# Start of the projection phase: bank of the last x transpose, order of the first two tiles and the modulation products, and extra warm-up matmuls

A Trainium2 kernel in raw Bass, reviewed for correctness before it was run.

## The reference

~~~python
import functools
import jax, jax.numpy as jnp
from jax import lax
import numpy as np
D_MODEL = 1024
BATCH = 1
SEQ = 512
DEPTH = 1
DEC_BATCH = 8
DEC_SEQ = 1
PAST_LEN = 256
PAGE_SIZE = 128
HEAD_DIM = 64
N_HEADS_A = 8
N_HEADS_B = 8
N_IDX_HEADS = 8
IDX_DIM = 64
TOPK_MAX = 256
D_FF = 4 * D_MODEL
Q_BLOCK = 128
FORGET_BIAS = 2.0
EPS = 1e-6
MASK_VALUE = -1e30
WIDTH_A = N_HEADS_A * HEAD_DIM
WIDTH_B = N_HEADS_B * HEAD_DIM
IN_SIZES = (WIDTH_A, WIDTH_A, WIDTH_A, WIDTH_B, WIDTH_B, WIDTH_B, N_IDX_HEADS * IDX_DIM, IDX_DIM, N_IDX_HEADS, N_HEADS_B, D_MODEL, D_MODEL)
D_IN = 3 * WIDTH_A + 3 * WIDTH_B + N_IDX_HEADS * IDX_DIM + IDX_DIM + N_IDX_HEADS + N_HEADS_B + 2 * D_MODEL
kernel_name = 'hybrid_dsa_fox_decode_step'
def rms_norm(x, g):
    xf = x.astype(jnp.float32)
    y = xf * lax.rsqrt(jnp.mean(xf * xf, axis=-1, keepdims=True) + EPS)
    return (y * g.astype(jnp.float32)).astype(x.dtype)
def topk_count(n_keys):
    return max(1, min(TOPK_MAX, n_keys // 4))
def alibi_slopes():
    return jnp.exp2(-8.0 * jnp.arange(1, N_HEADS_A + 1, dtype=jnp.float32) / N_HEADS_A)
def take_rows(a, idx):
    return jax.vmap(lambda ab, ib: ab[ib])(a, idx)
def project(h, w_in, b_forget, g_qa, g_ka, g_qb, g_kb):
    B, T, _ = h.shape
    z = h @ w_in
    cuts = [int(i) for i in np.cumsum(IN_SIZES)[:-1]]
    qa, ka, va, qb, kb, vb, qi, ki, wi, fl, ga, gb = jnp.split(z, cuts, axis=-1)
    heads = lambda a, n: a.reshape(B, T, n, HEAD_DIM)
    qa = rms_norm(heads(qa, N_HEADS_A), g_qa)
    ka = rms_norm(heads(ka, N_HEADS_A), g_ka)
    va = heads(va, N_HEADS_A)
    qb = rms_norm(heads(qb, N_HEADS_B), g_qb)
    kb = rms_norm(heads(kb, N_HEADS_B), g_kb)
    vb = heads(vb, N_HEADS_B)
    qi = qi.reshape(B, T, N_IDX_HEADS, IDX_DIM)
    wi = wi * (N_IDX_HEADS ** -0.5)
    logf = jax.nn.log_sigmoid((fl + b_forget).astype(jnp.float32)).astype(h.dtype)
    return qa, ka, va, qb, kb, vb, qi, ki, wi, logf, ga, gb
def index_scores(qi, wi, ki, qpos, kpos):
    s = jnp.einsum('bthd,bsd->bths', qi, ki).astype(jnp.float32) * (IDX_DIM ** -0.5)
    s = jnp.einsum('bths,bth->bts', jax.nn.relu(s), wi.astype(jnp.float32))
    return jnp.where(kpos[None, None, :] <= qpos[None, :, None], s, MASK_VALUE)
def sparse_attend(q, k_sel, v_sel, qpos, sel):
    logits = jnp.einsum('bthd,btkhd->bhtk', q, k_sel).astype(jnp.float32) * (HEAD_DIM ** -0.5)
    dist = (qpos[None, :, None] - sel).astype(jnp.float32)
    logits = logits - alibi_slopes()[None, :, None, None] * dist[:, None]
    logits = jnp.where((dist >= 0)[:, None], logits, MASK_VALUE)
    p = jax.nn.softmax(logits, axis=-1).astype(v_sel.dtype)
    return jnp.einsum('bhtk,btkhd->bthd', p, v_sel)
def forget_attend(q, k, v, Fq, Fk, qpos, kpos):
    logits = jnp.einsum('bthd,bshd->bhts', q, k).astype(jnp.float32) * (HEAD_DIM ** -0.5)
    logits = logits + (jnp.transpose(Fq, (0, 2, 1))[:, :, :, None] - jnp.transpose(Fk, (0, 2, 1))[:, :, None, :])
    logits = jnp.where((kpos[None, :] <= qpos[:, None])[None, None], logits, MASK_VALUE)
    p = jax.nn.softmax(logits, axis=-1).astype(v.dtype)
    return jnp.einsum('bhts,bshd->bthd', p, v)
def prompt_mix(qa, ka, va, qb, kb, vb, qi, ki, wi, logf):
    B, S = qa.shape[:2]
    n_blk = S // Q_BLOCK
    k_top = topk_count(S)
    pos = jnp.arange(S)
    F = jnp.cumsum(logf.astype(jnp.float32), axis=1)
    def blocks(a):
        return jnp.moveaxis(a.reshape(B, n_blk, Q_BLOCK, *a.shape[2:]), 1, 0)
    def one_block(args):
        qa_b, qi_b, wi_b, qb_b, F_b, qpos = args
        scores = index_scores(qi_b, wi_b, ki, qpos, pos)
        _, sel = lax.top_k(scores, k_top)
        oa_b = sparse_attend(qa_b, take_rows(ka, sel), take_rows(va, sel), qpos, sel)
        ob_b = forget_attend(qb_b, kb, vb, F_b, F, qpos, pos)
        return oa_b, ob_b
    oa, ob = lax.map(one_block, (blocks(qa), blocks(qi), blocks(wi), blocks(qb), blocks(F), pos.reshape(n_blk, Q_BLOCK)))
    unblock = lambda a: jnp.moveaxis(a, 0, 1).reshape(B, S, *a.shape[3:])
    return unblock(oa), unblock(ob)
def sample_mix(layer, cache_k_a, cache_v_a, cache_k_idx, cache_k_b, cache_v_b, cache_logf_b, page_table,
               qa, ka, va, qb, kb, vb, qi, ki, wi, logf):
    DB, T = qa.shape[:2]
    page = cache_k_a.shape[2]
    past = page_table.shape[1] * page
    L = past + T
    qpos = past + jnp.arange(T)
    kpos = jnp.arange(L)
    def paged_rows(pool):
        return pool[layer, page_table].reshape(DB, past, *pool.shape[3:])
    def gather_selected(pool, new, sel):
        in_past = sel < past
        ps = jnp.minimum(sel, past - 1)
        phys = jax.vmap(lambda pt, i: pt[i])(page_table, ps // page)
        rows_past = pool[layer, phys, ps % page]
        rows_new = take_rows(new, jnp.clip(sel - past, 0, T - 1))
        return jnp.where(in_past[..., None, None], rows_past, rows_new)
    ki_all = jnp.concatenate([paged_rows(cache_k_idx), ki], axis=1)
    scores = index_scores(qi, wi, ki_all, qpos, kpos)
    _, sel = lax.top_k(scores, topk_count(L))
    oa = sparse_attend(qa, gather_selected(cache_k_a, ka, sel), gather_selected(cache_v_a, va, sel), qpos, sel)
    kb_all = jnp.concatenate([paged_rows(cache_k_b), kb], axis=1)
    vb_all = jnp.concatenate([paged_rows(cache_v_b), vb], axis=1)
    F = jnp.cumsum(jnp.concatenate([paged_rows(cache_logf_b), logf], axis=1).astype(jnp.float32), axis=1)
    ob = forget_attend(qb, kb_all, vb_all, F[:, past:], F, qpos, kpos)
    return oa, ob
def run_layer(x, c, mix, w_ada, b_ada, g_norm1, w_in, b_forget, g_qa, g_ka, g_qb, g_kb,
              w_o_a, w_o_b, w_out, g_norm2, w_up, w_down):
    B, T, _ = x.shape
    mod = (jax.nn.silu(c) @ w_ada + b_ada)[:, None, :]
    shift1, scale1, gate1, shift2, scale2, gate2 = jnp.split(mod, 6, axis=-1)
    h = rms_norm(x, g_norm1) * (1.0 + scale1) + shift1
    qa, ka, va, qb, kb, vb, qi, ki, wi, logf, ga, gb = project(h, w_in, b_forget, g_qa, g_ka, g_qb, g_kb)
    oa, ob = mix(qa, ka, va, qb, kb, vb, qi, ki, wi, logf)
    merged = (jax.nn.sigmoid(ga) * (oa.reshape(B, T, WIDTH_A) @ w_o_a)
              + jax.nn.sigmoid(gb) * (ob.reshape(B, T, WIDTH_B) @ w_o_b))
    x = x + gate1 * (merged @ w_out)
    h2 = rms_norm(x, g_norm2) * (1.0 + scale2) + shift2
    x = x + gate2 * (jnp.square(jax.nn.relu(h2 @ w_up)) @ w_down)
    return x, (ka, va, ki, kb, vb, logf)
def setup_inputs(seed: int = 0) -> dict:
    key = jax.random.key(seed)
    ks = jax.random.split(key, 32)
    n_pages = PAST_LEN // PAGE_SIZE
    n_pool = (5 * DEC_BATCH * n_pages) // 4
    f32 = jnp.float32
    nrm = lambda k, shape, s=1.0: (s * jax.random.normal(k, shape)).astype(f32)
    gain = lambda k, shape: (1.0 + 0.05 * jax.random.normal(k, shape)).astype(f32)
    x_prompt = nrm(ks[0], (BATCH, SEQ, D_MODEL))
    x_sample = nrm(ks[1], (DEC_BATCH, DEC_SEQ, D_MODEL))
    cache_k_a = nrm(ks[2], (DEPTH, n_pool, PAGE_SIZE, N_HEADS_A, HEAD_DIM))
    cache_v_a = nrm(ks[3], (DEPTH, n_pool, PAGE_SIZE, N_HEADS_A, HEAD_DIM))
    cache_k_idx = nrm(ks[4], (DEPTH, n_pool, PAGE_SIZE, IDX_DIM))
    cache_k_b = nrm(ks[5], (DEPTH, n_pool, PAGE_SIZE, N_HEADS_B, HEAD_DIM))
    cache_v_b = nrm(ks[6], (DEPTH, n_pool, PAGE_SIZE, N_HEADS_B, HEAD_DIM))
    cache_logf_b = jax.nn.log_sigmoid(FORGET_BIAS + jax.random.normal(ks[7], (DEPTH, n_pool, PAGE_SIZE, N_HEADS_B))).astype(f32)
    page_table = jax.random.permutation(ks[8], n_pool)[:DEC_BATCH * n_pages].reshape(DEC_BATCH, n_pages).astype(jnp.int32)
    c_prompt = nrm(ks[9], (BATCH, D_MODEL))
    c_sample = nrm(ks[10], (DEC_BATCH, D_MODEL))
    w_ada = nrm(ks[11], (DEPTH, D_MODEL, 6 * D_MODEL), 0.5 * D_MODEL ** -0.5)
    b_ada = nrm(ks[12], (DEPTH, 6 * D_MODEL), 0.02)
    g_norm1 = gain(ks[13], (DEPTH, D_MODEL))
    w_in = nrm(ks[14], (DEPTH, D_MODEL, D_IN), D_MODEL ** -0.5)
    b_forget = (FORGET_BIAS + 0.1 * jax.random.normal(ks[15], (DEPTH, N_HEADS_B))).astype(f32)
    g_qa = gain(ks[16], (DEPTH, HEAD_DIM))
    g_ka = gain(ks[17], (DEPTH, HEAD_DIM))
    g_qb = gain(ks[18], (DEPTH, HEAD_DIM))
    g_kb = gain(ks[19], (DEPTH, HEAD_DIM))
    w_o_a = nrm(ks[20], (DEPTH, WIDTH_A, D_MODEL), WIDTH_A ** -0.5)
    w_o_b = nrm(ks[21], (DEPTH, WIDTH_B, D_MODEL), WIDTH_B ** -0.5)
    w_out = nrm(ks[22], (DEPTH, D_MODEL, D_MODEL), D_MODEL ** -0.5)
    g_norm2 = gain(ks[23], (DEPTH, D_MODEL))
    w_up = nrm(ks[24], (DEPTH, D_MODEL, D_FF), D_MODEL ** -0.5)
    w_down = nrm(ks[25], (DEPTH, D_FF, D_MODEL), D_FF ** -0.5)
    return {'x_prompt': x_prompt, 'x_sample': x_sample,
            'cache_k_a': cache_k_a, 'cache_v_a': cache_v_a, 'cache_k_idx': cache_k_idx,
            'cache_k_b': cache_k_b, 'cache_v_b': cache_v_b, 'cache_logf_b': cache_logf_b,
            'page_table': page_table, 'c_prompt': c_prompt, 'c_sample': c_sample,
            'w_ada': w_ada, 'b_ada': b_ada, 'g_norm1': g_norm1, 'w_in': w_in, 'b_forget': b_forget,
            'g_qa': g_qa, 'g_ka': g_ka, 'g_qb': g_qb, 'g_kb': g_kb,
            'w_o_a': w_o_a, 'w_o_b': w_o_b, 'w_out': w_out,
            'g_norm2': g_norm2, 'w_up': w_up, 'w_down': w_down}
def reference(x_prompt, x_sample, cache_k_a, cache_v_a, cache_k_idx, cache_k_b, cache_v_b, cache_logf_b,
              page_table, c_prompt, c_sample, w_ada, b_ada, g_norm1, w_in, b_forget, g_qa, g_ka, g_qb, g_kb,
              w_o_a, w_o_b, w_out, g_norm2, w_up, w_down):
    y_p, y_s = x_prompt, x_sample
    states_p, states_s = [], []
    for l in range(DEPTH):
        lw = (w_ada[l], b_ada[l], g_norm1[l], w_in[l], b_forget[l], g_qa[l], g_ka[l], g_qb[l], g_kb[l],
              w_o_a[l], w_o_b[l], w_out[l], g_norm2[l], w_up[l], w_down[l])
        y_p, st_p = run_layer(y_p, c_prompt, prompt_mix, *lw)
        mix_s = functools.partial(sample_mix, l, cache_k_a, cache_v_a, cache_k_idx, cache_k_b, cache_v_b,
                                  cache_logf_b, page_table)
        y_s, st_s = run_layer(y_s, c_sample, mix_s, *lw)
        states_p.append(st_p)
        states_s.append(st_s)
    k_a_p, v_a_p, k_idx_p, k_b_p, v_b_p, logf_p = (jnp.stack(s) for s in zip(*states_p))
    k_a_s, v_a_s, k_idx_s, k_b_s, v_b_s, logf_s = (jnp.stack(s) for s in zip(*states_s))
    return (y_p, y_s, k_a_p, v_a_p, k_idx_p, k_b_p, v_b_p, logf_p, k_a_s, v_a_s, k_idx_s, k_b_s, v_b_s, logf_s)
_drawn_inputs = setup_inputs
def setup_inputs(seed=0):
    import zlib
    import numpy as np
    out = dict(_drawn_inputs(seed))
    spreads = {}
    factors = {'cache_logf_b': 3.36, 'g_qa': 8.0, 'g_qb': 27.516, 'g_norm2': 2.673}
    for name, (base, spread) in spreads.items():
        noise = np.random.default_rng([zlib.crc32(name.encode()), seed]).standard_normal(out[name].shape)
        drawn = base * np.exp(spread * noise) if base else spread * noise
        out[name] = __import__('jax').numpy.asarray(drawn.astype(out[name].dtype))
    for name, factor in factors.items():
        out[name] = (out[name] * factor).astype(out[name].dtype)
    return out
~~~

## The kernel before

This version passed the check below.

Parts that the change does not touch are left out, as marked.

~~~python
from contextlib import ExitStack
import numpy as np
import concourse.bass as bass
from concourse import mybir
ALU = mybir.AluOpType
ACT = mybir.ActivationFunctionType
F32 = mybir.dt.float32
F32R = mybir.dt.float32r
I32 = mybir.dt.int32
AX_X = mybir.AxisListType.X
P = 128
DM = 1024
SEQ = 512
NS = 8
T = SEQ + NS
HALF = T // 2
H = 8
HD = 64
NCH = DM // P
QB = SEQ // P
PAGE = 128
NPAGE = 2
PAST = PAGE * NPAGE
L = PAST + 1
TOPK_P = 128
TOPK_S = L // 4
EPS = 1e-6
MASK = -1e30
TAKEN = -3e38
QK_SCALE = HD ** -0.5
SLOPES = [2.0 ** (-8.0 * (h + 1) / H) for h in range(H)]
QA, KA, VA, QBC, KBC, VBC, QI, KI, WI, FL, GA, GB = np.cumsum(
    [0, 512, 512, 512, 512, 512, 512, 512, 64, 8, 8, 1024]).tolist()
N_PAIRS = 8
T_SMALL, T_QI = 0, 1
T_PAIR = T_QI + 4
SLOTS = 8
HALVES_AT = [0, 1, 2, 3, 5, 7]
FIRST_HALF_AT = [4, 6]
T_GATE = T_PAIR + 3 * N_PAIRS
T_WO = T_GATE + 2 * NCH
T_MLP = T_WO + 2 * NCH
RAW = 4
SPL = 2
ADA_BLOCKS = 4
ADA_ORDER = [0, 2, 1, 3] + list(range(4, 12))
ADA_AT = [(p, s) for p in range(6) for s in range(0 if p in (1, 4) else 2, 4)]
N_H = NCH + 2
ROW_FL = 96
SHIFT2, SCALE2 = 24, 32
SIDE = [(1, 6), (1, 7), (2, 6), (2, 7),
# ... lines 52 to 54 left out
N_UNITS_S = 2 * NS
POOL_KEYS = [0, 1, 2, 3, 4, 5, 6, 7]
DVE_KEYS = [8, 9, 10, 11, 12, 13, 14, 15]
POOL_KEYS_AT = [(6, 5), (6, 7), (7, 0), (7, 2), (7, 3), (7, 5), (7, 6), (8, 0)]
DVE_KEYS_AT = [(8, 7), (9, 0), (9, 1), (9, 2), (9, 3)]
SUMS_AT = [(6, 7), (7, 0), (7, 1), (7, 3), (7, 4), (7, 6), (7, 7), (8, 1), (9, 0), (9, 0), (9, 1), (9, 2), (9, 3)]
PAGES_AT = [(6, 2), (6, 2), (6, 2), (7, 0), (7, 1), (7, 2), (7, 4), (7, 5), (7, 7), (8, 0), (8, 2), (8, 7), (8, 7), (9, 1), (9, 3)]
QUERY_AT = [(6, 3), (6, 3), (6, 6), (7, 0), (7, 1), (7, 3), (7, 4), (7, 6), (8, 4), (8, 4), (8, 7), (8, 7), (9, 1), (9, 1), (9, 3)]
INDEX_PAGES_AT = [(0, n // 2) for n in range(16)]
BATCHES_AT = [10, 11, 13, 14]
# ... lines 65 to 82 left out
def landed_value(i):
    return 16 * sum(dma_count(j) for j in range(i % RAW, i + 1, RAW))
def par(i):
    if i < T_GATE + 4:
        return int(i == T_QI)
# ... lines 88 to 90 left out
def layer(nc, a):
    ctx = ExitStack()
    with ctx:
        def sem(name):
            return ctx.enter_context(nc.semaphore(name))
# ... lines 96 to 244 left out
        bank = [ctx.enter_context(nc.psum_tensor(f"bank{i}", [P, SEQ], F32)) for i in range(8)]
        negf_d = nc.dram_tensor("negf_d", (H, SEQ), F32).ap()
        q_d = nc.dram_tensor("q_d", (2, NS, SEQ), F32).ap()
        wi_d = nc.dram_tensor("wi_d", (NS, H), F32).ap()
# ... lines 249 to 269 left out
        xt_act = sem("xt_act")
        xt_dve = sem("xt_dve")
        sq_ready = sem("sq_ready")
        sq_used = sem("sq_used")
# ... lines 274 to 281 left out
        mod_done = sem("mod_done")
        mod_row_ready = sem("mod_row_ready")
        mod_turned = sem("mod_turned")
        mod_ready = sem("mod_ready")
        nf_ready = sem("nf_ready")
        h_hi_ready = sem("h_hi_ready")
        h_lo_ready = sem("h_lo_ready")
        hi_ready = sem("hi_ready")
        lo_ready = sem("lo_ready")
        proj_done = sem("proj_done")
        act_evac = sem("act_evac")
# ... lines 293 to 378 left out
        def tile_dmas(i):
            dst = raw[:, i % RAW]
            if i == T_SMALL:
                return [(dst[:, :, 0:GA - KI], w_in_v[:, :, KI:GA])]
            if i < T_PAIR:
                col = QI + (i - T_QI) * P
            elif i < T_GATE:
                m, c = pair_mixer((i - T_PAIR) // 3)
                col = [[QBC, KBC, VBC], [QA, KA, VA]][m][(i - T_PAIR) % 3] + c * P
            elif i < T_WO:
                j = i - T_GATE
                col = [GA, GB][j % 2] + j // 2 * P
            else:
                m = i - T_WO
                if m < NCH:
                    return [(dst[:, 0:4], wob_v[:, :, m * P:(m + 1) * P]), (dst[:, 4:8], woa_v[:, :, m * P:(m + 1) * P])]
                return [(dst, wout_v[:, :, (m - NCH) * P:(m - NCH + 1) * P])]
            return [(dst, w_in_v[:, :, col:col + P])]
        wob_v = a["w_o_b"][0].rearrange("(k p) n -> p k n", p=P)
        woa_v = a["w_o_a"][0].rearrange("(k p) n -> p k n", p=P)
        wout_v = a["w_out"][0].rearrange("(k p) n -> p k n", p=P)
        N_SMALL = 13
        X_BANK = [0, 1, 4, 5, 0, 1, 4, 2]
        n_pool = a["cache_k_a"].shape[1]
        wup_v = a["w_up"][0].rearrange("(k p) n -> p k n", p=P)
        wdn_v = a["w_down"][0].rearrange("(k p) n -> p k n", p=P)
        sel_at = [0, 0, 256, 640]
        def width(qb):
            return (qb + 1) * P
        ITERATIONS = [(p, s) for p in range(N_PAIRS + 1) for s in range(SLOTS)] + [(N_PAIRS + 1, s) for s in range(5)]
        N_UNITS = N_PAIRS * 2 * QB
        SAMPLE_POWERS = [(5, 7), (6, 1), (8, 2), (8, 4)]
        K_BACK = 6
        def parts(i):
            s = split_slot(i)
            if s == 4:
                return w_hi3[:, :, :], w_lo3[:, :, :]
            return w_hi[:, s], w_lo[:, s]
        def unit_slope(U):
            m, c = pair_mixer(U // 8)
            return SLOPES[2 * c + U % 2] if m else 1.0
        def os_bank():
            return bank[6][:, 256:256 + 8 * NS].rearrange("p (c m b) -> p m c b", c=4, m=2)
        def wait_product(engine, n):
# ... lines 423 to 431 left out
        def _(sp):
# ... lines 433 to 440 left out
            def load(i):
                if i == T_SMALL:
                    sp.wait_ge(zeroed, 1)
                if i >= RAW:
                    sp.wait_ge(lo_ready, i - RAW + 1)
                for dst, src in tile_dmas(i):
                    sp.dma_start(dst, src).then_inc(raw_landed[i % RAW], 16)
# ... lines 448 to 523 left out
            def load_values(v):
                if v == 0:
                    sp.wait_ge(dist_ready, 1)
                    sp.wait_ge(pt_done, N_UNITS)
                elif v == 2:
                    sp.wait_ge(pv_done, N_UNITS // 2)
                elif 3 <= v < 6:
                    sp.wait_ge(prod_used, 2 * NS - 5 + v)
                elif v >= 6:
                    sp.wait_ge(pv_used, (v - 6) // 4 + 1)
                m, b = batch_unit(v)
# ... lines 535 to 599 left out
            for q in range(2):
                with sp.Fori(0, 4) as it:
                    for b in range(4):
                        i = T_MLP + 32 * q + b
                        sp.wait_ge(lo_ready, it * 4 + (i - RAW + 1))
                        sp.dma_start(raw[:, i % RAW], wup_v[:, :, bass.ds((it * 4 + (16 * q + b)) * P, P)])\
                            .then_inc(raw_landed[i % RAW], 16)
                with sp.Fori(0, 4) as it:
                    for b in range(4):
                        i = T_MLP + 32 * q + 16 + b
                        k0 = 16 * q + 8 * (b % 2)
                        sp.wait_ge(lo_ready, it * 4 + (i - RAW + 1))
                        sp.dma_start(raw[:, i % RAW], wdn_v[:, k0:k0 + NCH, bass.ds((it * 2 + b // 2) * P, P)])\
                            .then_inc(raw_landed[i % RAW], 16)
# ... lines 614 to 624 left out
        def _(pool):
# ... lines 626 to 677 left out
            pool.wait_ge(h_hi_ready, N_H)
            pool.wait_ge(h_lo_ready, N_H)
            pool.tensor_copy(cond_p[:, :, :], cond_t[:, :, :])
            pool.tensor_copy(fold_p[:, :], fold[:, :]).then_inc(cond_kept, 1)
            def power(n):
# ... lines 683 to 685 left out
                pool.tensor_tensor(rs8[:, :], ms8[:, :], neghalf[:, :], ALU.pow).then_inc(rstd_tok, 1)
            def rest_w(i):
                pool.wait_ge(lo_ready, i)
                pool.wait_ge(hi_ready, i + 1)
                pool.tensor_tensor(parts(i)[1], raw[:, i % RAW], parts(i)[0].bitcast(F32), ALU.subtract).then_inc(lo_ready, 1)
            def sample_power(n):
                pool.wait_ge(ts_ms, n + 1)
# ... lines 693 to 697 left out
            for p, s in ITERATIONS:
                if s == 0 and 1 <= p <= 5:
                    pool.wait_ge(masks_made, min(2 * p, 9))
                if p:
                    for i in split_at(p, s):
                        rest_w(i)
                if p < N_PAIRS and s in (2, 4):
                    power(2 * p + s // 2 - 1)
# ... lines 706 to 711 left out
                if (p, s) == (5, 5):
                    pool.wait_ge(lg_ready, 8 * 4)
                    pool.iota(dist_s[:, :], pattern=[[1, L]], base=-PAST, channel_multiplier=0, allow_small_or_imprecise_dtypes=True)\
                        .then_inc(s_consts, 1)
                if (p, s) in SAMPLE_POWERS:
                    sample_power(SAMPLE_POWERS.index((p, s)))
                if (p, s) in POOL_KEYS_AT:
                    product(POOL_KEYS[POOL_KEYS_AT.index((p, s))])
            pool.wait_ge(prod_dve, len(DVE_KEYS) - 1)
            pool.wait_ge(pv_done, N_UNITS // 2)
            pool.memset(ptz[:, :, :], 0.0).then_inc(s_consts, 1)
            pool.wait_ge(ms_ready, 1)
            pool.tensor_tensor(rs8[:, :], ms8[:, :], neghalf[:, :], ALU.pow).then_inc(rs_ready, 1)
        @block.tensor
        def _(pe):
            mm, tr = nc.tensor.matmul, nc.tensor.transpose
            def warm(n, bk=3):
                for _ in range(n):
                    mm(bank[bk][:, 0:P], ident[:, :], ident[:, :], start=True, stop=True)
            def turn_x(j, ts=range(QB)):
                if ts[0] == 0:
                    if j == 7:
                        pe.wait_ge(mod_row_ready, 1)
                    elif j >= 4:
                        pe.wait_ge([xt_act, xt_dve][j % 2], (j - 4) // 2 + 1)
                for t in ts:
                    last = tr(bank[X_BANK[j]][:, t * P:(t + 1) * P], x_tok[:, t, j * P:(j + 1) * P], ident[:, :])
                if ts[-1] == QB - 1:
                    last = tr(bank[6][:, 8 * j:8 * j + 8], x_stok[:, j * P:(j + 1) * P], ident[0:NS, 0:NS])
                    last.then_inc(xt_done, 1)
            def mod_product(t):
                if t >= 2:
                    pe.wait_ge(mod_row_ready, t - 1)
                if t == 2:
                    pe.wait_ge(xt_dve, 4)
                pe.wait_ge(ada_landed[t], 16)
                for r in range(2):
                    for j in range(4):
                        last = mm(bank[2 + t % 2][32 * j:32 * j + 32, :], cond_t[:, 4 * r + j, :], ada[:, t, 4 * r + j, :],
                                  start=r == 0, stop=r == 1)
                last.then_inc(mod_done, 1)
            def mod_turn(u):
                pe.wait_ge(mod_row_ready, u + 1)
                if u:
                    pe.wait_ge(mod_ready, u)
                for q in range(4):
                    last = mm(bank[7][:, 192 + 36 * u + 9 * q:192 + 36 * u + 9 * q + 9], mod_row[:, u % 2, q * P:(q + 1) * P], fold[:, :],
                              start=True, stop=True)
                last.then_inc(mod_turned, 1)
            pe.wait_ge(consts, 1)
            warm(20)
            pe.wait_ge(x_landed[0], 16)
            for j in range(4):
                turn_x(j, range(2))
            warm(8)
            pe.wait_ge(c_landed, 16 * 5)
            tr(bank[7][:, 0:64], vec_rows[:, :], ident[0:64, 0:64])
            for j in range(NCH):
                last = tr(bank[7][:, 64 + 9 * j:73 + 9 * j], cond[:, j * P:(j + 1) * P], ident[0:9, 0:9])
            last.then_inc(vec_done, 1)
            pe.wait_ge(xs_landed, 16)
            pe.wait_ge(x_landed[1], 16)
            for j in range(4):
                turn_x(j, range(2, QB))
            warm(8)
            pe.wait_ge(cond_ready, 1)
            mod_product(0)
            warm(8)
            pe.wait_ge(diag_ready, 1)
            for t in range(QB):
                mm(bank[3][:, t * P:(t + 1) * P], ones[:, :], rs_diag[:, t, :], start=True, stop=True)
            mm(bank[7][:, 136:136 + NS], ones[0:NS, :], rs_diag[0:NS, QB, 0:NS], start=True, stop=True).then_inc(rs_spread, 1)
            pe.wait_ge(rs_all_ready, 1)
            mod_turn(0)
            mod_product(1)
            turn_x(4)
            turn_x(5)
            mod_turn(1)
            turn_x(6)
            turn_x(7)
            def token_sums(src, col):
                for t in range(QB):
                    mm(bank[2][:, col + t:col + t + 1], src[:, t * P:(t + 1) * P], ones[:, 0:1], start=True, stop=True)
                return mm(bank[2][0:NS, col + QB:col + QB + 1], src[:, SEQ:T], ones[:, 0:1], start=True, stop=True)
            def norm_sums():
                pe.wait_ge(sq_used, NCH - 2)
                token_sums(nacc[:, :], 0)
                pe.wait_ge(sq_ready, NCH)
                token_sums(nrm[:, (NCH - 1) % 2, :], 8).then_inc(sums_done, 1)
            def spread_roots():
                pe.wait_ge(diag2_ready, 1)
                for t in range(QB):
                    mm(bank[3][:, t * P:(t + 1) * P], ones[:, :], rs_diag2[:, t, :], start=True, stop=True)
                mm(bank[6][:, 0:NS], ones[0:NS, :], rs_diag2[0:NS, QB, 0:NS], start=True, stop=True).then_inc(rs_spread2, 1)
            def half_tile(i, half, out, ks=range(NCH), src=(h_hi, h_lo), k0=0, first=True, last=True):
                n0 = half * HALF
                hi, lo = parts(i)
                for k in ks:
                    x_h, x_l = src[0][:, k0 + k, n0:n0 + HALF], src[1][:, k0 + k, n0:n0 + HALF]
                    mm(out, hi[:, k, :], x_h, start=first and k == ks[0], stop=False)
                    mm(out, hi[:, k, :], x_l, start=False, stop=False)
                    end = mm(out, lo[:, k, :], x_h, start=False, stop=last and k == ks[-1])
                return end
            def first_tiles(i, n):
                first = 0
                if n:
                    pe.wait_ge(hi_ready, i + 2)
                    pe.wait_ge(lo_ready, i + 2)
                else:
                    first = 4
                    for tile_ in (i, i + 1):
                        pe.wait_ge(hi_ready, tile_ + 1)
                        pe.wait_ge(lo_ready, tile_ + 1)
                        for k in range(first):
                            pe.wait_ge(h_lo_ready, k + 2)
                            for half in range(2):
                                half_tile(tile_, half, bank[half + 4 * par(tile_)][:, 0:HALF], ks=[k], first=k == 0, last=False)
                        mod_product(2 + tile_ - i)
                    mod_turn(2)
                    mod_turn(3)
                for k in range(first, NCH):
                    pe.wait_ge(h_lo_ready, N_H + k + 2 if n else k + 2 + k // 4)
                    for tile_ in (i, i + 1):
                        for half in range(2):
                            last = half_tile(tile_, half, bank[half + 4 * par(tile_)][:, 0:HALF], ks=[k], first=k == 0, last=k == NCH - 1)
                            if k == NCH - 1:
                                last.then_inc(proj_done, 1)
            def project(i, half, ks=range(NCH)):
                if ks[0] == 0:
                    if half == 0:
                        pe.wait_ge(hi_ready, i + 1)
                        pe.wait_ge(lo_ready, i + 1)
                    if i >= 1:
                        before = i - 1 if par(i - 1) == par(i) else i - 2
                        pe.wait_ge(act_evac, act_evac_value(before, half))
                end = half_tile(i, half, bank[half + 4 * par(i)][:, 0:HALF], ks, first=ks[0] == 0, last=ks[-1] == NCH - 1)
                if ks[-1] == NCH - 1:
                    end.then_inc(proj_done, 1)
            def mod_part(h):
                p = ADA_AT[h][0]
                if h == 0:
                    pe.wait_ge(smt_ready, 1)
                    pe.wait_ge(cond_kept, 1)
                elif h % 2 == 0:
                    pe.wait_ge(mod_ready, ADA_BLOCKS + h // 2)
                    pe.wait_ge(back_read, 2 * p)
# ... lines 858 to 866 left out
            def mod_turn_part(n):
                pe.wait_ge(mod_row_ready, ADA_BLOCKS + n + 1)
                for q in range(4):
                    last = mm(bank[3][:, 9 * q:9 * q + 9], mod_row[:, 0, q * P:(q + 1) * P], fold_p[:, :], start=True, stop=True)
# ... lines 871 to 938 left out
            def side_step(e):
# ... lines 940 to 942 left out
                if p == N_PAIRS:
                    pe.wait_ge(v_ready, p)
                elif e % 2:
                    pe.wait_ge(back_read, 2 * p + 2)
                else:
                    pe.wait_ge(tok_read, 2 * p + 2)
                if e < 4:
                    pe.wait_ge(kip_landed, 16 * 2 * NS * NPAGE)
                    for q in range(4):
                        last = tr(bk[:, q * P:(q + 1) * P], ki_pg[:, 4 * e + q].rearrange("p a d -> p (a d)"), ident[:, :])
                elif e == 4:
                    pe.wait_ge(side_read, 4)
                    pe.wait_ge(qzs_ready, 1)
                    for i in range(NS * NPAGE):
                        last = mm(bk[:, H * i:H * i + H], ki_pt[:, i, :], qzs[:, i // 2].rearrange("p c h -> p (c h)"),
                                  start=True, stop=True)
                elif e == 5:
                    pe.wait_ge(is_sum, 1)
                    for pg in range(NPAGE):
# ... lines 962 to 976 left out
            for p, s in ITERATIONS:
                U = SLOTS * (p - 1) + s
                if s < 4:
                    project(T_PAIR + 3 * p + HALVES_AT.index(s) // 2, HALVES_AT.index(s) % 2)
                elif p <= N_PAIRS:
                    if s in FIRST_HALF_AT:
                        project(T_PAIR + 3 * p + 2, FIRST_HALF_AT.index(s), range(4))
# ... lines 984 to 1049 left out
            def sample_outputs():
                pe.wait_ge(om_ready, 2)
                for c in range(4):
                    out = bank[6][:, 256 + 2 * NS * c:256 + 2 * NS * (c + 1)]
                    mm(out, om[:, c * P:(c + 1) * P], gather[:, :], start=True, stop=False)
                    for m in range(2):
                        last = mm(out[:, NS * m:NS * m + NS], [ts_b, ts_a][m][:, 2, c * P:(c + 1) * P], ident[0:NS, 0:NS],
                                  start=False, stop=m == 1)
                last.then_inc(os_done, 1)
            for i in range(T_GATE + 5, T_WO):
# ... lines 1060 to 1076 left out
            for g in range(2 * NCH):
                i, b = T_WO + g, 4 * (g % 2)
                pe.wait_ge(hi_ready, i + 1)
                pe.wait_ge(lo_ready, i + 1)
                for half in range(2):
                    if g >= 2:
                        pe.wait_ge(dve_evac, 2 * (g - 2) + half + 1)
                    if g < NCH:
                        half_tile(i, half, bank[b + half][:, 0:HALF], range(0, 4), (o_hi, o_lo))
                        half_tile(i, half, bank[b + half + 2][:, 0:HALF], range(4, 8), (o_hi, o_lo)).then_inc(proj_done, 1)
                    else:
                        if g == NCH:
                            pe.wait_ge(mf_hi, 2 * NCH - 1 + half)
                            pe.wait_ge(mf_lo, 2 * NCH - 1 + half)
                        half_tile(i, half, bank[b + half][:, 0:HALF]).then_inc(proj_done, 1)
            norm_sums()
            warm(10, 7)
            spread_roots()
            warm(8, 7)
            def up_tile(q, b, it):
                i = T_MLP + 32 * q + b
                pe.wait_ge(hi_ready, it * 4 + (i + 1))
                pe.wait_ge(lo_ready, it * 4 + (i + 1))
                for half in range(2):
                    pe.wait_ge(act_evac, it * 8 + (2 * T_WO + 32 * q + 2 * (b - 2) + half + 1))
                    half_tile(i, half, bank[half + 4 * (i % 2)][:, 0:HALF]).then_inc(proj_done, 1)
            first_tiles(T_MLP, 1)
            up_tile(0, 2, 0)
            up_tile(0, 3, 0)
            for q in range(2):
# ... lines 1107 to 1109 left out
                def down_tile(b, it):
# ... lines 1111 to 1113 left out
                    pe.wait_ge(u_lo_ready, 32 * q + 16 * (kg + 1))
                    pe.wait_ge(hi_ready, it * 4 + (i + 1))
                    pe.wait_ge(lo_ready, it * 4 + (i + 1))
                    for half in range(2):
                        if kg == 0:
                            pe.wait_ge(dve_evac, it * 4 + (32 + 16 * q + 2 * (mb - 2) + half + 1))
                        half_tile(i, half, bank[2 + half + 4 * mb][:, 0:HALF], src=(u_hi, u_lo), k0=8 * kg,
                                  first=kg == 0, last=kg == 1).then_inc(proj_done, 1)
                with pe.Fori(0, 3 if q else 4) as it:
                    for b in range(4):
# ... lines 1124 to 1140 left out
        def _(act):
            A = nc.scalar.activation
# ... lines 1143 to 1165 left out
            def store_x(j):
                act.wait_ge(xt_done, j + 1)
                A(x_t[:, j, 0:SEQ], bank[X_BANK[j]][:, :], ACT.Copy).then_inc(xt_act, 1)
            store_x(0)
            store_x(2)
# ... lines 1171 to 1178 left out
            def mod_rows(t):
                act.wait_ge(mod_done, t + 1)
                if t >= 2:
                    act.wait_ge(mod_turned, t - 1)
                A(mod_row[:, t % 2, :], bank[2 + t % 2][:, :], ACT.Copy).then_inc(mod_row_ready, 1)
            def round_chunk(src, j, value):
                act.wait_ge(nf_ready, value)
# ... lines 1186 to 1192 left out
            def round_w(i):
                act.wait_ge(raw_landed[i % RAW], landed_value(i))
                if i > SPL:
                    act.wait_ge(proj_done, 2 * (i - SPL + 1))
                A(parts(i)[0], raw[:, i % RAW], ACT.Copy).then_inc(hi_ready, 1)
            mod_rows(0)
            act.wait_ge(raw_landed[0], landed_value(0))
# ... lines 1200 to 1227 left out
            def store_gate(j, half):
# ... lines 1229 to 1234 left out
                if j >= 10:
                    A(gate[:, j, half * HALF:(half + 1) * HALF], bank[half + 4 * par(i)][:, 0:HALF], ACT.Sigmoid).then_inc(act_evac, 1)
                    return
                A(gate[:, j, half * HALF:(half + 1) * HALF], bank[half + 4 * par(i)][:, 0:HALF], ACT.Copy).then_inc(act_evac, 1)
            def exps(U):
                w = width(U % 8 // 2)
# ... lines 1241 to 1286 left out
            def mod_rows_part(n):
                act.wait_ge(part_used, 2 * n + 2)
                act.wait_ge(mod_turned, ADA_BLOCKS + n)
                A(mod_row[:, 0, :], bank[3][:, :], ACT.Copy).then_inc(mod_row_ready, 1)
            def side_store(e):
                bk = bank[2 + e % 2]
                act.wait_ge(side_done, e + 1)
                if e < 4:
                    ins = A(ki_pt[:, 4 * e:4 * e + 4, :], bk[:, :].rearrange("p (a c) -> p a c", a=4), ACT.Copy)
                elif e == 4:
                    ins = A(isr[:, :, :, :].rearrange("p b g h -> p (b g h)"), bk[:, 0:P], ACT.Relu)
                elif e == 5:
                    ins = A(srow[:, 0:PAST], bk[0:NS, 0:PAST], ACT.Copy)
                else:
                    ins = A(ts_b[:, [0, 1, 3, 2][e - 6], :] if e < 10 else ts_a[:, e - 10, :], bk[0:NS, :], ACT.Copy)
                ins.then_inc(side_read, 1)
            for i in range(T_PAIR):
                for half in range(2):
# ... lines 1305 to 1309 left out
                    c = i - T_QI
                    last = A(q_idx[:, c, lo:hi], bank[half + 4 * par(i)][:, 0:hi - lo], ACT.Copy)
                    if half == 1:
                        last = A(z_s[:, 24 + c, :], bank[1 + 4 * par(i)][:, hi - lo:HALF], ACT.Copy)
                    last.then_inc(act_evac, 1)
                if i:
# ... lines 1316 to 1325 left out
            for p, s in ITERATIONS:
                U = SLOTS * (p - 1) + s
# ... lines 1328 to 1407 left out
            def round_loop(i, it):
                act.wait_ge(raw_landed[i % RAW], it * 16 + landed_value(i))
                act.wait_ge(proj_done, it * 8 + 2 * (i - SPL + 1))
                A(w_hi[:, i % SPL], raw[:, i % RAW], ACT.Copy).then_inc(hi_ready, 1)
            def up_tile(q, b, it):
                n = 32 * q + 2 * b
# ... lines 1414 to 1451 left out
        def _(dve):
# ... lines 1453 to 1457 left out
            def store_x(j):
                dve.wait_ge(xt_done, j + 1)
                dve.tensor_copy(x_t[:, j, 0:SEQ], bank[X_BANK[j]][:, :]).then_inc(xt_dve, 1)
            def store_xs(f):
                cs = slice(4 * f, 4 * f + 4)
# ... lines 1463 to 1484 left out
            def norm_root():
                rest_w(T_MLP + 1)
                dve.wait_ge(sums_done, 1)
                dve.tensor_scalar(m8[:, 0:QB], bank[2][:, 8:8 + QB], 1.0 / DM, EPS, ALU.mult, ALU.add)
# ... lines 1489 to 1498 left out
            dve.wait_ge(xt_act, 2)
            dve.wait_ge(xt_dve, 2)
            dve.wait_ge(xs_dve, 1)
            for j in range(4):
# ... lines 1503 to 1513 left out
            def rest_h(src, j, value):
                dve.wait_ge(h_hi_ready, value)
                dve.tensor_tensor(h_lo[:, j, 0:SEQ], src[:, j % 2, 0:SEQ], h_hi[:, j, 0:SEQ].bitcast(F32),
                                  ALU.subtract).then_inc(h_lo_ready, 1)
            def first_half(f):
                cs, hs = slice(4 * f, 4 * f + 4), slice(8 + 4 * f, 12 + 4 * f)
                at = 5 * f
                dve.wait_ge(mod_ready, 2 * f + 2)
                link(dve.scalar_tensor_tensor(out=amul[:, cs, :], in0=mod_t[:, hs, :], scalar=1.0,
                                              in1=vec_t[:, 48 + 4 * f:52 + 4 * f].unsqueeze(2).to_broadcast([P, 4, 9]),
                                              op0=ALU.add, op1=ALU.mult))
                link(dve.tensor_tensor(nsm0[:, cs, :], xn[:, cs, SEQ:T], amul[:, cs, 1:9], ALU.mult))
                dve.tensor_tensor(nsm0[:, cs, :], nsm0[:, cs, :], mod_t[:, cs, 1:9], ALU.add).then_inc(nf_ready, 1)
                for j in range(4 * f, 4 * f + 4):
                    if j >= 2:
                        dve.wait_ge(h_lo_ready, j + (j >= 6))
                    dve.tensor_scalar(nrm0[:, j % 2, :], xn[:, j, 0:SEQ], amul[:, j, 0:1], mod_t[:, j, 0:1],
                                      ALU.mult, ALU.add).then_inc(nf_ready, 1)
                    if j % 4 == 0:
                        dve.wait_ge(nf_ready, at + 1)
                        dve.wait_ge(h_hi_ready, at + 1)
                        dve.tensor_tensor(h_lo[:, cs, SEQ:T], nsm0[:, cs, :], h_hi[:, cs, SEQ:T].bitcast(F32),
                                          ALU.subtract).then_inc(h_lo_ready, 1)
                    else:
                        rest_h(nrm0, j - 1, at + j % 4 + 1)
                    if j == 1:
                        rest_w(1)
                rest_h(nrm0, 4 * f + 3, at + 5)
            def scale_rows():
                link(dve.tensor_scalar(amul[:, :, :], mod_t[:, SCALE2:SCALE2 + NCH, :], 1.0, None, ALU.add))
                link(dve.tensor_tensor(amul[:, :, :], amul[:, :, :],
                                       vec_t[:, 56:64].unsqueeze(2).to_broadcast([P, NCH, 9]), ALU.mult))
            def rest_shifted(j):
                dve.wait_ge(h_hi_ready, N_H + j + 2)
                dve.scalar_tensor_tensor(out=h_lo[:, j, 0:SEQ], in0=nrm[:, j % 2, 0:SEQ], scalar=mod_t[:, SHIFT2 + j, 0:1],
                                         in1=h_hi[:, j, 0:SEQ].bitcast(F32), op0=ALU.add, op1=ALU.subtract).then_inc(h_lo_ready, 1)
            def norm_apply():
                dve.wait_ge(rs_spread2, 1)
                link(dve.tensor_tensor(nsm[:, 0], x_t[:, :, SEQ:T], bank[6][:, 0:NS].unsqueeze(1).to_broadcast([P, NCH, NS]), ALU.mult))
                link(dve.tensor_tensor(nsm[:, 0], nsm[:, 0], amul[:, :, 1:9], ALU.mult))
                dve.tensor_tensor(nsm[:, 0], nsm[:, 0], mod_t[:, SHIFT2:SHIFT2 + NCH, 1:9], ALU.add).then_inc(nf_ready, 1)
                for j in range(NCH):
                    if j >= 2:
                        dve.wait_ge(h_lo_ready, N_H + j)
                    dve.scalar_tensor_tensor(out=nrm[:, j % 2, 0:SEQ], in0=x_t[:, j, 0:SEQ], scalar=amul[:, j, 0:1], in1=bank[3][:, :],
                                             op0=ALU.mult, op1=ALU.mult).then_inc(nf_ready, 1)
                    if j == 0:
                        dve.wait_ge(nf_ready, N_H + 1)
                        dve.wait_ge(h_hi_ready, N_H + 1)
                        dve.tensor_tensor(h_lo[:, :, SEQ:T], nsm[:, 0], h_hi[:, :, SEQ:T].bitcast(F32), ALU.subtract).then_inc(h_lo_ready, 1)
                    else:
                        dve.wait_ge(nf_ready, N_H + j + 1)
                        rest_shifted(j - 1)
                rest_shifted(NCH - 1)
            def rest_w(i):
                dve.wait_ge(hi_ready, i + 1)
                dve.tensor_tensor(parts(i)[1], raw[:, i % RAW], parts(i)[0].bitcast(F32), ALU.subtract).then_inc(lo_ready, 1)
            mod_add(0)
            rest_w(0)
            store_x(5)
            mod_add(1)
            dve.wait_ge(xn_dve, 4)
            first_half(0)
            store_x(7)
            store_xs(1)
            dve.wait_ge(xt_act, 4)
            dve.wait_ge(xt_dve, 4)
            dve.wait_ge(xs_dve, 2)
            for j in range(4, NCH):
                scale_x(j)
            mod_add(2)
            mod_add(3)
            dve.wait_ge(xn_dve, NCH)
            first_half(1)
            rest_w(2)
            dve.wait_ge(small_landed, 16 * N_SMALL)
            dve.wait_ge(gq_consts, 1)
            dve.scalar_tensor_tensor(out=gq[:, 0:1], in0=gq_scale[:, 0:1], scalar=g_col[:, 2:3], in1=g_col[:, 0:1],
                                     op0=ALU.mult, op1=ALU.mult)
            dve.scalar_tensor_tensor(out=gq[:, 1:5], in0=gq_scale[:, 1:5], scalar=g_col[:, 3:4], in1=g_col[:, 1:2].to_broadcast([P, 4]),
                                     op0=ALU.mult, op1=ALU.mult)
            def index_sum(n):
                qb, h = 1 + n // H, n % H
                w = width(qb)
                dve.wait_ge(idx_relu, n + 1)
# ... lines 1599 to 1726 left out
            SAMPLE_STEPS = {
# ... lines 1728 to 1731 left out
                (6, 3): lambda: own_key(0), (7, 0): own_index,
                **{(7, s): lambda: top_s(1, False) for s in range(1, TOPK_S // 8)}, (8, 0): lambda: top_s(1, True),
                (8, 2): lambda: sample_square(2), (8, 3): lambda: sample_norm(2),
                (8, 4): lambda: sample_square(3), (8, 5): lambda: sample_norm(3), (8, 6): lambda: own_key(1),
# ... lines 1736 to 1751 left out
            dve.tensor_tensor(lf[rows, 1, :], lf[rows, 1, :], lf[rows, 0, :], ALU.max).then_inc(sm_ready, 1)
            rest_w(3)
            dve.wait_ge(lf_step, 1)
            dve.scalar_tensor_tensor(out=zsm[rows, :], in0=lf[rows, 0, :], scalar=0.0, in1=lf[rows, 3, :],
# ... lines 1756 to 1758 left out
            dve.tensor_tensor_scan(lf[rows, 1, 0:SEQ], ones[rows, 0:1].to_broadcast([H, SEQ]), lf[rows, 0, 0:SEQ], 0.0,
                                   ALU.mult, ALU.add).then_inc(negf_ready, 1)
            rest_w(4)
            dve.wait_ge(smt_ready, 1)
            dve.tensor_scalar(wi_tok[:, :, :], abias[:, :].rearrange("p (t c) -> p t c", t=QB)[:, :, 64:64 + H],
                              H ** -0.5, QK_SCALE, ALU.mult, ALU.mult).then_inc(sm_ready, 1)
            dve.wait_ge(sm_ready, 4)
            rest_w(5)
            rest_w(6)
            for p, s in ITERATIONS:
                U = SLOTS * (p - 1) + s
                if slot_before(p, s) in ADA_AT[1::2]:
                    mod_add_part(ADA_AT.index(slot_before(p, s)) // 2)
                if p == 0:
                    for i in split_at(p, s):
                        rest_w(i)
                    for n in range(3 * s, 3 * s + 3):
                        index_sum(n)
# ... lines 1777 to 1843 left out
            for i in range(T_GATE + 5, T_WO):
                if i == T_GATE + 5:
                    dve.wait_ge(lo_ready, T_GATE + 7)
                    product(13)
                    key_sum(13)
# ... lines 1849 to 1863 left out
                if i == T_GATE + 15:
                    sample_rest()
                rest_w(i + 2)
            for g in range(NCH):
                if g == 0:
# ... lines 1869 to 1910 left out
            def rest_loop(i, it):
                dve.wait_ge(hi_ready, it * 4 + (i + 1))
                dve.tensor_tensor(w_lo[:, i % SPL], raw[:, i % RAW], w_hi[:, i % SPL].bitcast(F32), ALU.subtract).then_inc(lo_ready, 1)
            for q in range(2):
                with dve.Fori(0, 4) as it:
# ... lines 1916 to 1949 left out
_OUTS = [("y_p", (1, SEQ, DM)), ("y_s", (NS, 1, DM))] + [
    (name + group, (1, *lead, *shape)) for group, lead in (("_p", (1, SEQ)), ("_s", (NS, 1)))
    for name, shape in (("k_a", (H, HD)), ("v_a", (H, HD)), ("k_idx", (HD,)), ("k_b", (H, HD)), ("v_b", (H, HD)), ("logf", (H,)))]
def kernel(**inputs):
# ... lines 1954 to 1959 left out
    for name, value in inputs.items():
        v = _np.ascontiguousarray(value)
        arrays[f"in_{name}"] = v
        aps[name] = nc.dram_tensor(f"in_{name}", v.shape, _mybir.dt.from_np(v.dtype), kind="ExternalInput").ap()
    for name, shape in _OUTS:
        aps[name] = nc.dram_tensor(f"out_{name}", shape, F32, kind="ExternalOutput").ap()
# ... lines 1966 to 1969 left out
~~~

## The change

The last chunk of x is turned through bank 5 instead of bank 2, so the third modulation product no longer waits for that chunk's evacuation. The first projection tile then runs as its chunks become ready, both remaining modulation products follow at once, and the second tile's first four chunks are split around the two modulation turns. The residual of weight tile 1 leaves the vector engine's critical stretch, and short dummy matmuls in banks 7 and 6 keep the tensor engine's clock up through the waits.

~~~diff
--- before.py
+++ after.py
@@ -397,9 +397,9 @@
         wob_v = a["w_o_b"][0].rearrange("(k p) n -> p k n", p=P)
         woa_v = a["w_o_a"][0].rearrange("(k p) n -> p k n", p=P)
         wout_v = a["w_out"][0].rearrange("(k p) n -> p k n", p=P)
         N_SMALL = 13
-        X_BANK = [0, 1, 4, 5, 0, 1, 4, 2]
+        X_BANK = [0, 1, 4, 5, 0, 1, 4, 5]
         n_pool = a["cache_k_a"].shape[1]
         wup_v = a["w_up"][0].rearrange("(k p) n -> p k n", p=P)
         wdn_v = a["w_down"][0].rearrange("(k p) n -> p k n", p=P)
         sel_at = [0, 0, 256, 640]
@@ -729,11 +729,9 @@
                 for _ in range(n):
                     mm(bank[bk][:, 0:P], ident[:, :], ident[:, :], start=True, stop=True)
             def turn_x(j, ts=range(QB)):
                 if ts[0] == 0:
-                    if j == 7:
-                        pe.wait_ge(mod_row_ready, 1)
-                    elif j >= 4:
+                    if j >= 4:
                         pe.wait_ge([xt_act, xt_dve][j % 2], (j - 4) // 2 + 1)
                 for t in ts:
                     last = tr(bank[X_BANK[j]][:, t * P:(t + 1) * P], x_tok[:, t, j * P:(j + 1) * P], ident[:, :])
                 if ts[-1] == QB - 1:
@@ -741,10 +739,8 @@
                     last.then_inc(xt_done, 1)
             def mod_product(t):
                 if t >= 2:
                     pe.wait_ge(mod_row_ready, t - 1)
-                if t == 2:
-                    pe.wait_ge(xt_dve, 4)
                 pe.wait_ge(ada_landed[t], 16)
                 for r in range(2):
                     for j in range(4):
                         last = mm(bank[2 + t % 2][32 * j:32 * j + 32, :], cond_t[:, 4 * r + j, :], ada[:, t, 4 * r + j, :],
@@ -788,8 +784,9 @@
             turn_x(5)
             mod_turn(1)
             turn_x(6)
             turn_x(7)
+            warm(8, 7)
             def token_sums(src, col):
                 for t in range(QB):
                     mm(bank[2][:, col + t:col + t + 1], src[:, t * P:(t + 1) * P], ones[:, 0:1], start=True, stop=True)
                 return mm(bank[2][0:NS, col + QB:col + QB + 1], src[:, SEQ:T], ones[:, 0:1], start=True, stop=True)
@@ -818,18 +815,29 @@
                     pe.wait_ge(hi_ready, i + 2)
                     pe.wait_ge(lo_ready, i + 2)
                 else:
                     first = 4
-                    for tile_ in (i, i + 1):
-                        pe.wait_ge(hi_ready, tile_ + 1)
-                        pe.wait_ge(lo_ready, tile_ + 1)
-                        for k in range(first):
-                            pe.wait_ge(h_lo_ready, k + 2)
-                            for half in range(2):
-                                half_tile(tile_, half, bank[half + 4 * par(tile_)][:, 0:HALF], ks=[k], first=k == 0, last=False)
-                        mod_product(2 + tile_ - i)
+                    def chunk(tile_, k):
+                        pe.wait_ge(h_lo_ready, k + 2)
+                        for half in range(2):
+                            half_tile(tile_, half, bank[half + 4 * par(tile_)][:, 0:HALF], ks=[k], first=k == 0, last=False)
+                    pe.wait_ge(hi_ready, 1)
+                    pe.wait_ge(lo_ready, 1)
+                    for k in range(first):
+                        chunk(0, k)
+                        warm(2, 7)
+                    mod_product(2)
+                    mod_product(3)
+                    pe.wait_ge(hi_ready, 2)
+                    pe.wait_ge(lo_ready, 2)
+                    pe.wait_ge(xt_dve, 4)
+                    chunk(1, 0)
+                    chunk(1, 1)
                     mod_turn(2)
                     mod_turn(3)
+                    chunk(1, 2)
+                    chunk(1, 3)
+                    warm(6, 6)
                 for k in range(first, NCH):
                     pe.wait_ge(h_lo_ready, N_H + k + 2 if n else k + 2 + k // 4)
                     for tile_ in (i, i + 1):
                         for half in range(2):
@@ -1535,10 +1543,8 @@
                         dve.tensor_tensor(h_lo[:, cs, SEQ:T], nsm0[:, cs, :], h_hi[:, cs, SEQ:T].bitcast(F32),
                                           ALU.subtract).then_inc(h_lo_ready, 1)
                     else:
                         rest_h(nrm0, j - 1, at + j % 4 + 1)
-                    if j == 1:
-                        rest_w(1)
                 rest_h(nrm0, 4 * f + 3, at + 5)
             def scale_rows():
                 link(dve.tensor_scalar(amul[:, :, :], mod_t[:, SCALE2:SCALE2 + NCH, :], 1.0, None, ALU.add))
                 link(dve.tensor_tensor(amul[:, :, :], amul[:, :, :],
@@ -1573,8 +1579,9 @@
             store_x(5)
             mod_add(1)
             dve.wait_ge(xn_dve, 4)
             first_half(0)
+            rest_w(1)
             store_x(7)
             store_xs(1)
             dve.wait_ge(xt_act, 4)
             dve.wait_ge(xt_dve, 4)
~~~

## The check

The check is the build for the chip, then a run in the instruction-level simulator with its race detector on. The run must end, and the outputs must be finite and agree with the reference within bounds. The ways it can end:

A. it passes
B. a data race: two accesses to the same memory (SBUF, PSUM or DRAM) that nothing orders, a PSUM bank conflict among them
C. a semaphore race: a wait that different increments can meet, or an increment or clear that is not ordered with a wait and can change what the wait sees
D. deadlock or hang: instructions wait on each other for ever, whether the build finds the cycle, the simulator stops, or the run times out
E. NaN or inf turns up in an output or on the way
F. wrong values: finite, but they differ from the reference by more than the check allows
G. a read of memory that was never written or still holds another tile's data, or an access out of bounds
H. the build refuses the kernel: no space, an operand or instruction that the hardware rules do not allow, or a check of the builder such as low-precision accumulation
I. the chip stops the program with an error

## The review, before the run

**Bank 5, new home of x chunk 7.** `turn_x(7)` now waits `xt_dve >= (7-4)//2+1 = 2`, which is `store_x(3)`, the previous reader of bank 5. The next writer is tile 1, half 1 (`par(1)=1`, banks 4 and 5). The new `pe.wait_ge(xt_dve, 4)` before `chunk(1, 0)` covers `store_x(7)`. Safe.

**Bank 4.** ACT's `store_x(6)` reads it and tile 1, half 0 overwrites it. Every wait that stood before tile 1 in the old order still stands: `hi_ready` 2, `lo_ready` 2, `h_lo_ready` up to 5, `mod_row_ready` 1 and `xt_dve` 4. `mod_row_ready` 2 is added. No worse than before.

**Banks 2 and 3.** `mod_product(2)` waits `mod_row_ready >= 1`, so `mod_rows(0)` has read bank 2, and no x chunk passes through it any more. `mod_product(3)` waits `mod_row_ready >= 2`, so bank 3 is free. Safe.

**Banks 0 and 1.** The `h_lo_ready >= 2` wait follows `store_x(5)` on DVE. The ACT side is unchanged.

**Counts.** `first_half(0)` raises `h_lo_ready` to 1 for the samples and to 2..5 for chunks 0..3, so `k + 2` is right. `rest_w(1)` still lies between `rest_w(0)` and `rest_w(2)`, so `lo_ready` 2 keeps its meaning.

**Deadlock.** `mod_turn(3)` needs `mod_ready` 3, hence `mod_add(2)`. DVE reaches that after `first_half(0)`, `rest_w(1)`, `store_x(7)` and `store_xs(1)`. None of these needs `chunk(1, 2)` or later. `mod_rows(3)` needs `mod_done` 4 and `mod_turned` 2, both available. `load(5)` on SP waits a little longer for `lo_ready` 2, with no cycle visible.

**Numerics.** Each of the four accumulations starts at k=0 in its own bank. The warm-ups use other banks, so no `start` clears an open group.

**`warm(6, 6)`.** Bank 6 holds sample transposes read by `store_xs(1)`, which comes after `store_x(7)` on DVE, so `xt_dve` 4 alone would not cover it. `mod_turn(3)` has already waited `mod_ready` 3, which is later in DVE order. Safe.

**`warm(2, 7)` in the tile 0 loop.** `chunk(0, 0)` waits `h_lo_ready >= 2`. That comes from `first_half(0)`, which itself waits `mod_ready` 2. `mod_add(1)` has therefore finished with bank 7. Safe.

**`warm(8, 7)` after `turn_x(7)`: the least trusted place.** It writes `bank[7][:, 0:P]`. Just before, `mod_turn(1)` wrote bank 7, columns 228 to 263, for DVE's `mod_add(1)` to read.

After `mod_turn(1)` the PE waits only for `xt_act >= 2` in `turn_x(6)` and `xt_dve >= 2` in `turn_x(7)`. Those are `store_x(2)` and `store_x(3)`, both long past. Nothing makes the PE wait for `mod_ready` 2 before the warm-up.

DVE need not be quick either. `mod_turn(1)` waits for `mod_row_ready` 2 and for `mod_add(0)` (`pe.wait_ge(mod_ready, u)`), not for any later DVE work. After `mod_add(0)` DVE has `rest_w(0)` over 1024 fp32 columns and `store_x(5)` over 512, well over a microsecond together, before `mod_add(1)`. After `mod_turn(1)` the PE does eight 128-column transposes, two small ones and the eight warm-ups. The read can fall among the PE writes.

The columns differ, so no value is overwritten. But the Trainium skill's PSUM page says that two engines on one bank and quadrant collide even at disjoint columns, and that the hardware does not arbitrate. The kernel respects this elsewhere: each `mod_turn(u)` writes its own 36 columns and still waits `mod_ready >= u`, a wait with no byte-level purpose. The new warm-up skips it. Bank 3 would have been free here, since `mod_turn(1)` waited `mod_row_ready` 2.

The remaining doubt is that `mod_add` itself is not shown, and that the detector might compare bytes only.

A 0.21, B 0.70, C 0.01, D 0.03, E 0.01, F 0.02, G 0.01, H 0.005, I 0.005.

Forecast: B.

## The result

The version failed with a data race.

~~~text
PsumBankConflict: PSUM bank conflict (core 0): DVE READ(bank7) and the earlier PE WRITE(bank7) both use PSUM bank 7, partitions 0-31, and nothing orders them: the earlier instruction is PE instruction #127 and engine DVE is only synchronized with PE instructions through #112. Two engines may not access one 2048-byte PSUM bank within the same 32-partition quadrant at the same time, reads included and whether or not their bytes overlap (here partitions 0-127 on PE and 0-127 on DVE): the bank is one single-ported RAM per partition and the hardware does not arbitrate. On trn2 the NEFF runs to completion and NRT reports TRAINIUM_NC_ERROR_TYPE_PSUM_COLLISION (NRT_EXEC_COMPLETED_WITH_ERR, code 1004), a colliding read can return corrupted data and a colliding Activation or DVE write is mostly dropped; measured for every pairing of a PE write, an Activation read or write and a DVE read or write in one block, clean across quadrants and across banks. Order the two with a semaphore wait, or put them on different banks. (neuron-cc's scheduler fences such pairs, in a pass concourse does not run; Tile serializes the accesses to each PSUM bank.)
Prior Instruction I-1687 :  PE Matmult out=[dt.float32@bank7_set:[[512, 128], [1, 128]]] in=[dt.float32@ident_49_set:[[128, 128], [1, 128]], dt.float32@ident_49_set:[[128, 128], [1, 128]]] start_tensor_calc=True stop_tensor_calc=True tile_size=(128, 128) tile_position=(0, 0) 
Current Instruction I-9423 : DVE TensorTensor wait:S[mod_turned]>=2 out=[dt.float32@mod_t_54_set+72:[[432, 128], [1, 36]]] in=[dt.float32@bank7_set+228:[[512, 128], [1, 36]], dt.float32@vec_t_53_set+8:[[64, 128], [1, 4], [0, 9]]] op=AluOpType.add  update:S[mod_ready]++1
~~~

## The repair

A later version passed the same check. Against the failing version:

~~~diff
--- before.py
+++ after.py
@@ -779,19 +779,19 @@
             mm(bank[7][:, 136:136 + NS], ones[0:NS, :], rs_diag[0:NS, QB, 0:NS], start=True, stop=True).then_inc(rs_spread, 1)
             pe.wait_ge(rs_all_ready, 1)
             mod_turn(0)
             mod_product(1)
             turn_x(4)
             turn_x(5)
             mod_turn(1)
             turn_x(6)
             turn_x(7)
-            warm(8, 7)
+            warm(8)
             def token_sums(src, col):
                 for t in range(QB):
                     mm(bank[2][:, col + t:col + t + 1], src[:, t * P:(t + 1) * P], ones[:, 0:1], start=True, stop=True)
                 return mm(bank[2][0:NS, col + QB:col + QB + 1], src[:, SEQ:T], ones[:, 0:1], start=True, stop=True)
             def norm_sums():
                 pe.wait_ge(sq_used, NCH - 2)
                 token_sums(nacc[:, :], 0)
                 pe.wait_ge(sq_ready, NCH)
                 token_sums(nrm[:, (NCH - 1) % 2, :], 8).then_inc(sums_done, 1)
@@ -818,31 +818,31 @@
                     first = 4
                     def chunk(tile_, k):
                         pe.wait_ge(h_lo_ready, k + 2)
                         for half in range(2):
                             half_tile(tile_, half, bank[half + 4 * par(tile_)][:, 0:HALF], ks=[k], first=k == 0, last=False)
                     pe.wait_ge(hi_ready, 1)
                     pe.wait_ge(lo_ready, 1)
                     for k in range(first):
                         chunk(0, k)
-                        warm(2, 7)
+                        warm(2)
                     mod_product(2)
                     mod_product(3)
                     pe.wait_ge(hi_ready, 2)
                     pe.wait_ge(lo_ready, 2)
                     pe.wait_ge(xt_dve, 4)
                     chunk(1, 0)
                     chunk(1, 1)
                     mod_turn(2)
                     mod_turn(3)
                     chunk(1, 2)
                     chunk(1, 3)
-                    warm(6, 6)
+                    warm(6)
                 for k in range(first, NCH):
                     pe.wait_ge(h_lo_ready, N_H + k + 2 if n else k + 2 + k // 4)
                     for tile_ in (i, i + 1):
                         for half in range(2):
                             last = half_tile(tile_, half, bank[half + 4 * par(tile_)][:, 0:HALF], ks=[k], first=k == 0, last=k == NCH - 1)
                             if k == NCH - 1:
                                 last.then_inc(proj_done, 1)
             def project(i, half, ks=range(NCH)):
                 if ks[0] == 0:
~~~

## Which parts matter

Each of these was run through the same check:

- only the part of the repair at lines 788 to 788 (from `warm(8, 7)`) of the failing version: passed the check
- only the part of the repair at lines 827 to 827 (from `warm(2, 7)`) of the failing version: failed with a data race, as before
- only the part of the repair at lines 839 to 839 (from `warm(6, 6)`) of the failing version: failed with a data race, as before

## Why

The fault is the added line `warm(8, 7)` after `turn_x(7)`. Each of its matmuls writes `bank[7][:, 0:P]`, while the vector engine may still be reading columns 228 to 263 of the same bank.

**The two parties.** The DVE instruction in the message waits for `mod_turned` 2, reads 36 columns at `bank7_set+228` and increments `mod_ready`. In `mod_turn(u)` the output starts at column `192 + 36 * u`, so 228 means u = 1, and the reader is `mod_add(1)`. The PE instruction is a 128-column product of `ident` with `ident`, which, in the code shown, only `warm` issues.

**Which warm-up.** Count PE matmuls and transposes from the start of the block, leaving out waits:

- `warm(20)` ends at 20, the first half of x at 28 and `warm(8)` at 36.
- The nine transposes into bank 7 end at 45, the second half of x at 57 and `warm(8)` at 65.
- `mod_product(0)` ends at 73, `warm(8)` at 81 and the five spreads at 86.
- `mod_turn(0)` ends at 90, `mod_product(1)` at 98, `turn_x(4)` and `turn_x(5)` at 108.
- `mod_turn(1)` is 109 to 112.

That fits "only synchronized with PE instructions through #112": `mod_turned` 2 is raised by the last matmul of `mod_turn(1)`. The two remaining `turn_x` calls take five each, 113 to 122, so the new warm-up is 123 to 130 and #127 is its fifth matmul.

**Why nothing orders them.** After `mod_turn(1)` the PE waits only for `xt_act` 2 and `xt_dve` 2, which are the stores of chunks 2 and 3. DVE still has `rest_w(0)` and `store_x(5)` in front of `mod_add(1)`. In the old version the next PE write to bank 7 was `mod_turn(2)`, and that waits for `mod_ready` 2 first. The new warm-up comes before that wait. The columns differ, but the rule is by bank and 32-partition quadrant.

**What the repair does.** The part runs settle it. Changing `warm(8, 7)` to `warm(8)` alone passes. Changing only `warm(2, 7)` or only `warm(6, 6)` fails as before, so those two edits have nothing to do with the fault. The original lines were already ordered. `chunk(0, 0)` waits for `h_lo_ready` 2, which follows `mod_add(1)` on DVE. `mod_turn(3)` waits for `mod_ready` 3, which follows `store_xs(1)`.

The edit is a cure, not a way past the checker. `warm(8)` writes bank 3. Its last contents came from `mod_product(1)`, and `mod_turn(1)` had already waited for `mod_row_ready` 2, so ACT had copied them out. Its next reader, `mod_rows(3)`, waits for `mod_done` 4, later in PE order.

Keeping bank 7 and adding `pe.wait_ge(mod_ready, 2)` before the warm-up should also order the pair, at the price of a stall (not run).

The rest of the change, with chunk 7 in bank 5, the new tile order and the moved `rest_w(1)`, stays in the passing version and is not at fault. The runs do not show whether the warm-ups save time, or how often the two accesses would meet on hardware.

## On a chip

Yes, it could do harm. By the Trainium skill's page on PSUM, a PE write and a VectorE read in one bank and quadrant at the same time are not arbitrated even at disjoint columns: the run ends with status 1004 and the read can return wrong data, here the modulation values that `mod_add(1)` puts into `mod_t`. Whether the two would meet in time on a chip was not run.

## The review in hindsight

The review was right, in both letter and line. The deciding step was to take the PE waits between `mod_turn(1)` and `warm(8, 7)` and ask what they prove: "Nothing makes the PE wait for `mod_ready` 2 before the warm-up." It then listed the DVE work in front of `mod_add(1)` to show that the read could come late, and applied the bank rule despite the disjoint columns. The message names that same pair.

It also separated this warm-up from the other two. It cleared `warm(2, 7)` through `h_lo_ready` and `warm(6, 6)` through `mod_ready` 3, and the run that repairs only line 788 bears both out. It named bank 3 as free, which is the bank the repair uses.

One of its stated doubts, that the detector might compare bytes only, is answered by the message: it objects "whether or not their bytes overlap". No real flaw stands out.

## What to carry to other kernels

A dummy matmul whose result nobody reads is still a PSUM write, so its bank needs the same ordering against other engines as a real one. When such filler is added, find the waits the PE has passed before it, and check that they prove every access by another engine to what the bank already holds has finished, whatever the columns, and that later accesses by other engines wait for the filler. A wait that looks needless by bytes, like `mod_ready` in `mod_turn`, may be what keeps two engines off one bank, and work on that bank placed ahead of it loses that protection.
